# A change to a kernel

A Trainium2 kernel in raw Bass. Each change is traced through the code before it is run; then its result is given, and at the end why.

## The inputs

From the reference program:

~~~python
D_MODEL = 1024
BATCH = 1
SEQ = 256
DEPTH = 2
CHUNK = 64
N_A_LAYERS = DEPTH // 2
N_B_LAYERS = DEPTH - N_A_LAYERS
EPS = 1e-6
MA_HEADS = 8
MA_QK = 64
MA_V = D_MODEL // MA_HEADS
MA_CONV = 4
MA_QK_COLS = 2 * MA_HEADS * MA_QK
MA_PROJ = MA_QK_COLS + 2 * D_MODEL + 2 * MA_HEADS
SB_HEADS = 16
SB_DIM = D_MODEL // SB_HEADS
SB_BLOCK = 128
PEER_HEADS = 8
PEER_NKEYS = 128
PEER_EXPERTS = PEER_NKEYS * PEER_NKEYS
PEER_QDIM = 256
PEER_TOPK = 16
PEER_BLOCK = 128
N_EVEN = (DEPTH + 1) // 2
N_ODD = DEPTH // 2
DIFF_HEADS = 4
DIFF_QK_DIM = 64
DIFF_V_DIM = 2 * DIFF_QK_DIM
ATTN_Q_BLOCK = 128
MOBA_HEADS = 4
MOBA_HEAD_DIM = 128
MOBA_BLOCK = 256
MOBA_TOPK = 3
MOBA_Q_CHUNK = 64
DIFF_QK_W = DIFF_HEADS * 2 * DIFF_QK_DIM
DIFF_V_W = DIFF_HEADS * DIFF_V_DIM
MOBA_W = MOBA_HEADS * MOBA_HEAD_DIM
HY_IN_W = 2 * DIFF_QK_W + DIFF_V_W + 3 * MOBA_W
HY_MIX_W = DIFF_V_W + MOBA_W
GLA_HEADS = 4
GLA_K_W = D_MODEL // 2
GLA_V_W = D_MODEL
GLA_DK = GLA_K_W // GLA_HEADS
LN_EPS = 1e-5
def setup_inputs(seed=0):
    out = dict(first_inputs(seed))
    for name, value in second_inputs(seed + 1).items():
        if name != "x":
            out[name + "_2"] = value
    return out
def setup_inputs(seed=0):
    import zlib
    import numpy as np
    out = dict(_drawn_inputs(seed))
    spreads = {}
    factors = {'ada_b': 3.009,
     'norm_mix_g': 5.918,
     'norm_ffn_g': 4.028,
     'ma_hnorm_g': 7.322,
     'kv_ada_b': 8.0,
     'kv_norm_g': 7.892,
     'k_norm_g': 8.0,
     'sb_q_norm_g': 8.0,
     'diff_lambda_2': 2.998,
     'diff_subln_2': 30.19,
     'gla_b_gate_2': 8.0,
     'gla_norm_2': 26.594}
    for name, (base, spread) in spreads.items():
        noise = np.random.default_rng([zlib.crc32(name.encode()), seed]).standard_normal(out[name].shape)
        drawn = base * np.exp(spread * noise) if base else spread * noise
        out[name] = jnp.asarray(drawn.astype(out[name].dtype))
    for name, factor in factors.items():
        out[name] = (out[name] * factor).astype(out[name].dtype)
    return out
~~~

## The kernel

This version passes the check below. Parts that the changes do not touch are left out, as marked.

~~~python
import math
import numpy as np
import concourse.bass as bass
from concourse import mybir
from concourse.alu_op_type import AluOpType as ALU
from contextlib import ExitStack
D = 1024
T = 256
TB = T // 128
RING = 4
SPLITS = 4
EPS = 1e-6
# ... lines 13 to 27 left out
    BOUNDS.append((_pattern, len(KINDS), len(KINDS) + len(_pattern) * _n))
    for _kind in _pattern * _n:
        (POS if _kind == "s" else ADA_POS).append(len(KINDS))
        KINDS.append(_kind)
ADA_ROWS = len(ADA_POS) // 8
TAIL = 3
SPLIT_TURNS = (0, 1, 2, 4, 5, 6, 7, 8)
NORMS = {"mix0": (0, 0, 1), "ffn0": (1, 3, 4), "kv": (2, 8, 9), "mix1": (3, 6, 7), "ffn1": (4, 11, 12)}
LN_TURNS = {6: 0, 7: 1, 8: 2}
CHUNK_GROUPS = ((0, 1), (1, 2), (2, 4), (4, 6), (6, 8))
GROUPS = len(CHUNK_GROUPS)
OUT_GROUPS = [4 if n == 3 else GROUPS for n in range(9)]
SRC_PARTS = {0: 3, 1: 5, 2: 5, 4: 5}
GATE_ROW = (2, 5, 10, 13)
HEAD, BODY = 28, 24
STEP_AT = [j for j in range(52, 125) if (j - 52) % 8 != 7]
STEPS_BY = [sum(at <= j for at in STEP_AT) for j in range(128)]
# ... lines 45 to 50 stand in the diff
    return 16 * (pos // RING + 1)
def stride(positions, first, step, times):
    d = positions[first + step] - positions[first]
    assert d % RING == 0 and all(positions[first + step * i] == positions[first] + d * i for i in range(times))
    return d
def build(nc, io, out):
    fp32 = mybir.dt.float32
    fp32r = mybir.dt.float32r
    u32 = mybir.dt.uint32
    fp16 = mybir.dt.float16
    ACT = mybir.ActivationFunctionType
    AX = mybir.AxisListType
    pe, act, dve, pool, sp = nc.tensor, nc.scalar, nc.vector, nc.gpsimd, nc.sync
    ctx = ExitStack()
    with ctx:
        def sem(name):
            return ctx.enter_context(nc.semaphore(name))
        def sbuf(name, shape, dtype=fp32):
            return ctx.enter_context(nc.sbuf_tensor(name, shape, dtype))
# ... lines 70 to 76 stand in the diff
        with nc.sbuf_tensor("step_places", [128, 2, 2, 4, 128], fp16) as step_places, nc.sbuf_tensor("pick_parts", [128, 64, 2, 4, 2], fp16) as pr_parts:
            pass
        hidden = sbuf("hidden_split", [128, 3, 2, T], fp32r)
        mods = sbuf("mods", [128, ADA_ROWS, 8])
# ... lines 81 to 92 stand in the diff
        normed_low = arena[:, 0:2 * D].rearrange("p (c t) -> p c t", t=T)
        normed_tok = arena[:, 3 * D:5 * D].rearrange("p (c t) -> p c t", t=T)
        HIGH, REST = 0, 1
        class Place:
            def __init__(self, start=COMMON, end=ROUTE + 768):
                self.at, self.end = start, end
            def __call__(self, *shape, parts=128):
                n = int(np.prod(shape))
                v = arena[0:parts, self.at:self.at + n]
                self.at += n
                assert self.at <= self.end, self.at
                if len(shape) == 2:
                    v = v.rearrange("p (a b) -> p a b", b=shape[1])
                elif len(shape) == 3:
                    v = v.rearrange("p (a b c) -> p a b c", b=shape[1], c=shape[2])
                elif len(shape) == 4:
                    v = v.rearrange("p (a b c d) -> p a b c d", b=shape[1], c=shape[2], d=shape[3])
                return v
        class Chain:
            def __init__(self, eng, name):
                self.eng, self.sem, self.n = eng, sem(name), 0
            def __call__(self, *instructions):
# ... lines 115 to 117 left out
                self.eng.wait_ge(self.sem, self.n)
        after_dve = Chain(dve, "dve_step_done")
# ... lines 120 to 122 left out
        consts_in = sem("consts_in")
# ... lines 124 to 154 left out
        activated_ready = sem("activated_ready")
        product_ready = sem("product_ready")
        halves_summed = sem("wide_halves_summed")
        halves_copied = sem("second_halves_copied")
# ... lines 159 to 172 left out
        def first_of(bank):
            return ps[:, bank, 0:T]
        def second_of(bank):
            return ps[:, bank, T:2 * T]
        def splits_until(eng, n):
            eng.wait_ge(split_ready, n)
        def high(n, i=0, step=1):
# ... lines 180 to 183 left out
            act.activation(wsplit[:, n % SPLITS, HIGH, :], ring[:, slot(POS[n]), :], ACT.Copy).then_inc(high_ready, 1)
# ... lines 185 to 187 left out
        def rest(eng, n, i=0, step=1):
            eng.wait_ge(high_ready, i * step + (n + 1))
            w = wsplit[:, n % SPLITS]
            eng.tensor_tensor(w[:, REST, :], ring[:, slot(POS[n]), :], w[:, HIGH, :].bitcast(fp32), ALU.subtract).then_inc(split_ready, 1)
# ... lines 192 to 196 left out
        def chunk_split(turn, c):
            for m, (first, _) in enumerate(CHUNK_GROUPS):
                if turn is not None and c == first:
# ... lines 200 to 215 left out
        def lin_rows(n0, bank, turn=None, tail=False, split=None, split0=0, between=None, bank_free=None, rows_of=lambda part, c: hTsplit[:, part, c, :]):
# ... lines 217 to 295 left out
        def gate_w_act(src):
            act.activation(gate_w(HIGH), src, ACT.Copy).then_inc(gate_w_high, 1)
# ... lines 298 to 340 left out
        def turn_act(n):
            for c0, c1 in CHUNK_GROUPS:
                act.wait_ge(turned, 4 * n + c0 // 2 + 1)
                act.activation(hTsplit[:, HIGH, c0:c1], turned_group(c0, c1), ACT.Copy).then_inc(turned_out, 1)
# ... lines 345 to 465 left out
        def ln_sum_dve(tb, columns, bank=0):
# ... lines 467 to 472 left out
        def ln_part_dve(tb, half, bank=0):
# ... lines 474 to 481 left out
        def layer_norm_dve(k, done_tiles, n0, bank=0):
# ... lines 483 to 578 left out
        def silu_row_act(bank):
            act.wait_ge(silu_spread, 1)
            act.activation(silu_row[:], ps[:, bank:bank + 2, :].rearrange("p a b -> p (a b)"), ACT.Copy).then_inc(silu_row_ready, 1)
# ... lines 582 to 594 left out
        def gate_down0_sp():
            sp.wait_ge(ada_used, 104)
            gate_in_sp(1, edge_b)
# ... lines 598 to 600 left out
        def gate_peer1_sp():
            sp.wait_ge(pr_built, 2 * STEPS)
            gate_in_sp(3, edge_b)
        def gate_spread_pe(k, bank):
            row = GATE_ROW[k]
            pe.wait_ge(mod_ready, row + 1)
            for c in range(8):
                mm = pe.matmul(ps[:, bank + c // 4, (c % 4) * 128:(c % 4 + 1) * 128], mods[:, row, c:c + 1].broadcast_to([128, 128]), ident[:],
                               start=True, stop=True)
            mm.then_inc(gate_spread, 1)
        def gate_act(k, bank, dst):
            act.wait_ge(gate_spread, 1)
            act.activation(dst, ps[:, bank:bank + 2, :].rearrange("p a b -> p (a b)"), ACT.Copy).then_inc(gate_ready, 1)
        PAIRS = 6
        def up_bank(j):
            return 2 + j if j < 2 else 4 + j % 3
        def up_tile(j):
# ... lines 618 to 624 stand in the diff
                if wait:
                    pe.wait_ge(activated_ready, i * PAIRS + (jbefore + j - 2))
                w = wsplit[:, (n0 + p) % SPLITS]
                for c in range(8):
                    chunk_split(turn, c)
                    if j == n - 1:
                        mm = passes(first_of(up_bank(j)), lambda part: w[:, part, c * 128:(c + 1) * 128], lambda part: hTsplit[:, part, c, :], c == 0, c == 7)
                    else:
                        mm = wide_passes(up_bank(j), lambda part: w[:, part, c * 128:(c + 1) * 128], hTsplit[:, :, c, :], c == 0, c == 7)
                mm.then_inc(tiles_used, 1)
            def down(j, p, i, start):
                split_wait(n0, p, i)
                pe.wait_ge(hidden_ready, i * PAIRS + (jbefore + j + 1))
                w = wsplit[:, (n0 + p) % SPLITS]
                for b in range(TB):
                    for half in range(2):
                        mm = passes(ps[:, 2 * b + half, :], lambda part: hidden[:, j % 3, part, b * 128:(b + 1) * 128],
# ... lines 642 to 649 left out
            def turn(i, first):
                for j in range(PAIRS):
                    up(j + 2, 2 + 2 * j, i, not first or j >= 1)
                    if first and j == 0:
                        pe.wait_ge(activated_ready, jbefore + 2)
                    down(j, 3 + 2 * j, i, first and j == 0)
# ... lines 656 to 664 left out
        def dense_act(n0, n, jbefore, pbefore):
            def split_high(p, i):
                high(n0 + p, i, 2 * PAIRS)
            def second_half(j, i, wait):
# ... lines 669 to 671 left out
                if j == n - 1:
                    act.activation(activated[:, j % 3, :], first_of(up_bank(j)), ACT.Relu).then_inc(halves_copied, 1)
                else:
                    act.activation(activated[:, j % 3, :], second_of(up_bank(j)), ACT.Copy).then_inc(halves_copied, 1)
            def hidden_top(j, i, wait):
# ... lines 677 to 679 left out
                act.activation(hidden[:, j % 3, HIGH, :], activated[:, j % 3, :], ACT.Copy).then_inc(hidden_high, 1)
# ... lines 681 to 701 left out
        def dense_dve(n0, n, jbefore, pbefore, beside):
            def split_rest(p, i):
                rest(dve, n0 + p, i, 2 * PAIRS)
            def summed(j, i):
                dve.wait_ge(halves_copied, i * PAIRS + (halves_before + pbefore + j + 1))
                a = activated[:, j % 3, :]
                dve.tensor_tensor(a, a, first_of(up_bank(j)), ALU.add).then_inc(activated_ready, 1)
# ... lines 709 to 716 left out
            def step(j, splits, i):
                summed(j, i)
# ... lines 719 to 735 left out
            dve.wait_ge(halves_copied, halves_before + pbefore + n)
# ... lines 737 to 739 left out
        acts_early = arena[:, 0:EARLY * T].rearrange("p (t j) -> p t j", j=EARLY)
        acts_late = arena[:, EARLY * T:ROUTE].rearrange("p (t j) -> p t j", j=128 - EARLY)
        activated = edge_a.rearrange("p (a t) -> p a t", a=3)
# ... lines 743 to 778 left out
        def mlstm_pool():
# ... lines 780 to 782 left out
            for dst, src in ((ml_wg, io["ml_wg"]), (ml_bif, io["ml_bif"]), (ml_conv_w, io["ml_conv_w"]), (ml_mask, io["ml_mask"]),
                             (ml_sel, io["ml_sel"]), (ml_pick, io["ml_pick"]), (ml_hnorm, io["ml_hnorm"])):
# ... lines 785 to 879 left out
        def mlstm_act():
# ... lines 881 to 883 left out
            act.activation(ml_gate_w(HIGH), ml_gate_src(), ACT.Copy).then_inc(gate_w_high, 1)
# ... lines 885 to 891 left out
            def tap(c):
                act.wait_ge(tiles_used, ML_T + c + 1)
                act.activation(ml_y[:, c % 2, :], ps[:, QK_BANK[c], 0:T], ACT.Copy, scale=ml_conv_w[:, c, 3:4]).then_inc(ml_tap, 1)
# ... lines 895 to 915 left out
            act.activation(ml_cols, ps[:, 6, 0:16].rearrange("p (a h) -> p a h", a=2), ACT.Copy).then_inc(ml_cols_ready, 1)
# ... lines 917 to 924 left out
            def out_high(h):
# ... lines 926 to 928 left out
                act.activation(mlstm_out(HIGH, h), ml_x[:, h % 2], ACT.Copy).then_inc(ml_xh, 1)
# ... lines 930 to 939 left out
            for tb in range(TB):
                act.activation(ml_v[:, tb], ps[:, 2 * tb:2 * tb + 2, :].rearrange("p a b -> p (a b)"), ACT.Copy).then_inc(ml_v_r, 1)
# ... lines 942 to 965 left out
        def mlstm_dve():
            dve.wait_ge(silu_c_ready, 1)
            for a in range(16):
# ... lines 969 to 977 left out
                elif a == 8:
# ... lines 979 to 981 left out
                elif a == 9:
# ... lines 983 to 1071 left out
                if h == 7:
                    two_out(0)
                rest(dve, ML_T + 18 + h)
                gated(h)
                if h == 5:
                    rstd(0)
            variance(1)
            rest(dve, ML_O + 2)
            two_out(2)
            rstd(1)
            rest(dve, ML_O + 3)
            rest(dve, ML_O + 4)
            two_out(4)
            rest(dve, ML_O + 5)
            two_out(6)
            rest(dve, ML_O + 6)
            scale_dve("ffn0")
# ... lines 1089 to 1095 stand in the diff
        BLOCKS = ((0, 2, 16, 0), (2, 2, 8, 32), (4, 12, 4, 48))
        assert all(any(a0 <= a < a0 + na and b < nb for a0, na, nb, _ in BLOCKS) for a in range(16) for b in range(16) if (a + 1) * (b + 1) <= 16)
        PAIRS_KEPT = 96
        pr_cand, pr_c2 = pr(TB, 8, PAIRS_KEPT), pr(TB, PAIRS_KEPT)
        pr_g, pr_e = pr(TB, 8, 16), pr(TB, 8, 16)
        pr_pos, pr_half = pr(TB, 8, 16).bitcast(u32), pr(2, TB * 128).bitcast(u32)
        pr_halff = ps[:, 0, :].rearrange("p (n a c) -> p n a c", n=2, a=TB)
        pr_eq = pr(2, TB * 128, 16)
        pr_block, pr_mix = pr(3, TB * 128), pr(2, TB * 128)
        pr_shift, pr_mask = pr(TB * 128).bitcast(u32), pr(TB * 128).bitcast(u32)
        pr_sel = pr(2, TB, 128)
        pr_sum = pr(2, TB * 8)
        pr_iota = edge_a[:, 0:64].bitcast(fp16)
        pr_places = edge_a[:, 64:64 + 2 * T].bitcast(fp16).rearrange("p (q n a d) -> p q n a d", n=2, a=4, d=2)
# ... lines 1110 to 1116 stand in the diff
             "onehots_ready", "weighted_onehots_ready", "routing_built", "done_tiles_weighted",
             "routing_kept", "tile_weighted"))
        def step_weights(q):
            return ps[:, q % 3, :].rearrange("p (a j) -> p a j", a=STEP)
        def with_step(j):
            return STEP_AT.index(j) if j in STEP_AT else None
# ... lines 1123 to 1129 stand in the diff
            if not isinstance(i, int):
                return acts_late[:, :, bass.ds(i * BODY + (j - EARLY), 1)].rearrange("p t a -> p (t a)")
            return acts_early[:, :, j] if j < EARLY else acts_late[:, :, j - EARLY]
# ... lines 1133 to 1139 stand in the diff
            tq, tu, td = FIRST[f"peer{l}q"], FIRST[f"up{l}"], FIRST[f"down{l}"]
            turn_pe(turn)
            def score(s):
                pe.wait_ge(pr_q_out, 16 * l + s + 1)
                if s >= 2:
                    pe.wait_ge(pr_s_out, 16 * l + s - 1)
                for tb in range(TB):
                    mm = pe.matmul(ps[:, 2 + s % 2, tb * 128:(tb + 1) * 128], pr_q[:, s % 2, tb * 128:(tb + 1) * 128],
                                   pr_sk[:, s % 2, :], start=True, stop=True)
                mm.then_inc(pr_scored, 1)
            first_two_cols(tq, ps[:, 0, 0:T], ps[:, 1, 0:T], turn)
            pe.wait_ge(pr_par, 32 * (l + 1))
            score(0)
            for s in range(2, 16):
                pe.wait_ge(pr_q_out, 16 * l + s - 1)
                lin_cols(tq + s, ps[:, s % 2, 0:T])
                score(s - 1)
            def up(j):
                if j >= 3:
                    pe.wait_ge(activated_ready, 128 * l + j - 2)
                if j - 3 >= FIRST_STEP:
                    pe.wait_ge(pr_weighted, weighted_count(l, j - 3))
                if wide(j):
# ... lines 1163 to 1169 left out
            def routing(q):
# ... lines 1171 to 1175 left out
                for a in range(STEP):
                    for part in range(2):
                        mm = pe.matmul(ps[:, q % 3, 128 * a:128 * a + 128], step_places[:, q % 2, 0, a, :], step_weights_in[:, q % 2, part, a, :],
# ... lines 1179 to 1223 left out
        def peer_act(l, turn, norm, scaled):
            tq, tu, td = FIRST[f"peer{l}q"], FIRST[f"up{l}"], FIRST[f"down{l}"]
            rms_act(2 * l + 1, tq)
            modulated_turn_act(turn, norm, scaled)
            high(tq + 2)
            def scores_out(s):
                act.wait_ge(pr_scored, 16 * l + s + 1)
                if s >= 2:
                    act.wait_ge(pr_topped, 16 * l + s - 1)
                act.activation(pr_s[:, s % 2], ps[:, 2 + s % 2, 0:T].rearrange("p (a n) -> p a n", a=2), ACT.Copy).then_inc(pr_s_out, 1)
            for s in range(16):
                act.wait_ge(tiles_used, tq + s + 1)
                if s >= 2:
                    act.wait_ge(pr_scored, 16 * l + s - 1)
                act.activation(pr_q[:, s % 2, :], ps[:, s % 2, 0:T], ACT.Copy).then_inc(pr_q_out, 1)
                high(tq + s + 3)
                if s:
# ... lines 1241 to 1247 stand in the diff
                    act.activation(acts(j), acts(j), ACT.Gelu).then_inc(activated_ready, 1)
                    return
                kept, bank = STEP * STEPS_BY[j], ps[:, 4 + j % 3]
                if kept:
                    step = act.activation(bank[:, 0:kept], bank[:, 0:kept], ACT.Gelu)
                if kept < T:
                    step = act.activation(acts(j)[:, kept:T], bank[:, kept:T], ACT.Gelu)
                step.then_inc(activated_ready, 1)
                high(tu + j + 3)
            def hidden_top(j, i=0):
                if not (isinstance(i, int) and j < 3):
                    act.wait_ge(tiles_used, i * BODY + (td + j - 2))
                act.activation(hidden[:, j % 3, HIGH, :], acts(j, i), ACT.Copy).then_inc(hidden_high, 1)
            def hidden_first(j):
                act.wait_ge(pr_routed, STEPS * (l + 1))
                act.wait_ge(pr_built, STEPS * (l + 1))
                hidden_top(j)
            def keep(q):
                act.wait_ge(pr_routed, STEPS * l + q + 1)
                act.activation(acts_late[:, STEP * q:STEP * q + STEP, STEP_AT[q] - EARLY:], step_weights(q)[:, :, STEP_AT[q]:], ACT.Copy).then_inc(pr_kept, 1)
# ... lines 1268 to 1270 left out
            for j in range(128):
# ... lines 1272 to 1280 left out
                if j == HEAD + 3:
                    act.wait_ge(pr_cols_t, l + 1)
                    for n in range(2):
                        src = ps[:, 2, T * n:T * n + T].rearrange("p (q a) -> p q a", a=STEP).unsqueeze(3).broadcast_to([128, STEPS, STEP, 2])
                        act.activation(pr_places[:, :, n], src, ACT.Copy).then_inc(pr_cols_out, 1)
# ... lines 1286 to 1295 left out
                        hidden_top(3 + k, i)
            for j in range(3 + 5 * BODY, 128):
                high(td + j)
                hidden_top(j)
        def peer_dve(l, turn):
            tq, tu, td = FIRST[f"peer{l}q"], FIRST[f"up{l}"], FIRST[f"down{l}"]
            norm_turn_dve(turn, normed_low)
            rests_dve(tq)
            dve.wait_ge(pr_par, 32 * (l + 1))
            def both(f):
                after_dve(*[f(tb) for tb in range(TB)])
            def top16(src, spare, val, idx):
                both(lambda tb: dve.max(val(tb)[:, 0:8], src(tb)))
                both(lambda tb: dve.max_index(idx(tb)[:, 0:8], val(tb)[:, 0:8], src(tb)))
                both(lambda tb: dve.match_replace(spare(tb), val(tb)[:, 0:8], src(tb), -3.0e38))
                both(lambda tb: dve.max(val(tb)[:, 8:16], spare(tb)))
                both(lambda tb: dve.max_index(idx(tb)[:, 8:16], val(tb)[:, 8:16], spare(tb)))
            for s in range(16):
# ... lines 1314 to 1320 stand in the diff
                    last = dve.tensor_tensor(pr_cand[:, tb, :, at:at + na * nb].rearrange("p h (a b) -> p h a b", b=nb),
                                             v[:, :, 0, a0:a0 + na].unsqueeze(3).broadcast_to([128, 8, na, nb]),
                                             v[:, :, 1, 0:nb].unsqueeze(2).broadcast_to([128, 8, na, nb]), ALU.add)
            after_dve(last)
            for h in range(8):
                top16(lambda tb: pr_cand[:, tb, h], lambda tb: pr_c2[:, tb], lambda tb: pr_g[:, tb, h], lambda tb: pr_pos[:, tb, h])
            g = pr_g.rearrange("p a h k -> p (a h) k")
            e = pr_e.rearrange("p a h k -> p (a h) k")
            dve.tensor_tensor(e, g, g[:, :, 0].unsqueeze(2).broadcast_to([128, 16, 16]), ALU.subtract).then_inc(pr_exp_in, 1)
            flat = pr_pos.rearrange("p a h k -> p (a h k)")
            m1, m2, place = pr_block[:, 0], pr_block[:, 1], pr_block[:, 2]
            after_dve(dve.tensor_copy(place, flat))
            after_dve(dve.tensor_scalar(m1, place, float(BLOCKS[1][3]), None, ALU.is_ge), dve.tensor_scalar(m2, place, float(BLOCKS[2][3]), None, ALU.is_ge))
            after_dve(dve.tensor_tensor(pr_mix[:, 0], m1, m2, ALU.add),
                      dve.scalar_tensor_tensor(out=pr_mix[:, 1], in0=m1, scalar=2.0, in1=m2, op0=ALU.mult, op1=ALU.add))
            after_dve(dve.tensor_scalar(pr_shift, pr_mix[:, 0], -1.0, 4.0, ALU.mult, ALU.add),
                      dve.tensor_scalar(pr_mask, pr_mix[:, 1], -4.0, 15.0, ALU.mult, ALU.add))
            after_dve(dve.tensor_tensor(pr_half[:, 0], flat, pr_shift, ALU.logical_shift_right),
                      dve.tensor_tensor(pr_half[:, 1], flat, pr_mask, ALU.bitwise_and))
            after_dve(dve.tensor_copy(pr_halff, pr_half.rearrange("p n (a c) -> p n a c", a=2)))
            first = pr_halff[:, 0].rearrange("p a c -> p (a c)")
            after_dve(dve.scalar_tensor_tensor(out=first, in0=m1, scalar=-2.0, in1=first, op0=ALU.mult, op1=ALU.add))
            after_dve(dve.scalar_tensor_tensor(out=first, in0=m2, scalar=-6.0, in1=first, op0=ALU.mult, op1=ALU.add))
            for n in range(2):
                idx = pr_idxf.rearrange("p t (h a) k -> p t h a k", a=2)[:, :, :, n, :]
                at = pr_halff[:, n].rearrange("p t (h k) -> p t h k", h=8)
                for a in range(16):
                    last = dve.scalar_tensor_tensor(out=pr_eq[:, n, :, a].rearrange("p (t h k) -> p t h k", t=TB, h=8), in0=at, scalar=float(a),
                                                    in1=idx[:, :, :, a].unsqueeze(3).broadcast_to([128, TB, 8, 16]), op0=ALU.is_equal, op1=ALU.mult)
                after_dve(last)
                after_dve(dve.tensor_reduce(pr_sel[:, n].rearrange("p a c -> p (a c)"), pr_eq[:, n], AX.X, ALU.add))
            dve.wait_ge(pr_exp, l + 1)
            after_dve(dve.tensor_reduce(pr_sum[:, 0], e, AX.X, ALU.add))
            after_dve(dve.reciprocal(pr_sum[:, 1], pr_sum[:, 0]))
            dve.tensor_tensor(g, e, pr_sum[:, 1].unsqueeze(2).broadcast_to([128, 16, 16]), ALU.mult).then_inc(pr_chosen, 1)
            def up_rest(j):
                rest(dve, tu + j)
                if HEAD <= j < HEAD + 16 and (j - HEAD) % 2:
# ... lines 1359 to 1365 stand in the diff
                dve.wait_ge(activated_ready, 128 * l + STEP_AT[q])
                early, late = acts_early[:, tokens, :], acts_late[:, tokens, 0:STEP_AT[q] - EARLY]
                dve.tensor_tensor(early, early, g[:, :, 0:EARLY], ALU.mult)
                dve.tensor_tensor(late, late, g[:, :, EARLY:STEP_AT[q]], ALU.mult).then_inc(pr_routed, 1)
            def weigh_tile(j):
                n = STEP * STEPS_BY[j]
                dve.wait_ge(activated_ready, 128 * l + j + 1)
                dve.wait_ge(pr_kept, STEPS * l + STEPS_BY[j])
                place = acts(j)[:, 0:n]
                dve.tensor_tensor(place, place, ps[:, 4 + j % 3, 0:n], ALU.mult).then_inc(pr_weighted, 1)
# ... lines 1376 to 1382 stand in the diff
            def pairs(v):
                return v.unsqueeze(2).broadcast_to([128, STEP, 64, 2])
            def onehots(q):
                if q >= 2:
                    dve.wait_ge(pr_built, STEPS * l + q - 1)
                two_iotas = pr_iota.rearrange("p (j d) -> p j d", d=2).unsqueeze(1).broadcast_to([128, 2 * STEP, 64, 2])
                dve.tensor_tensor(step_places[:, q % 2].rearrange("p n a (j d) -> p (n a) j d", d=2), two_iotas,
                                  pr_places[:, q].rearrange("p n a d -> p (n a) d").unsqueeze(2).broadcast_to([128, 2 * STEP, 64, 2]),
                                  ALU.is_equal).then_inc(pr_places_r, 1)
            def weighted_onehots(q):
                dve.wait_ge(pr_places_r, STEPS * l + q + 1)
                step = dve.tensor_tensor(step_weights_in[:, q % 2].rearrange("p k a (j d) -> p k a j d", d=2),
                                         step_places[:, q % 2, 1].rearrange("p a (j d) -> p a j d", d=2).unsqueeze(1).broadcast_to([128, 2, STEP, 64, 2]),
                                         pr_parts[:, q].unsqueeze(3).broadcast_to([128, 2, STEP, 64, 2]), ALU.mult)
                step.then_inc(pr_parts_r, 1)
            def down_rest(j, i=0):
                if not (isinstance(i, int) and j < 3):
                    rest(dve, td + j, i, BODY)
                else:
                    dve.wait_ge(pr_routed, STEPS * (l + 1))
                dve.wait_ge(hidden_high, i * BODY + (128 * l + j + 1))
                dve.tensor_tensor(hidden[:, j % 3, REST, :], acts(j, i), hidden[:, j % 3, HIGH, :].bitcast(fp32), ALU.subtract).then_inc(hidden_ready, 1)
                if l == 0 and j % 2 == 1 and j < 112:
                    ada_dve(48 + j // 2, edge_b)
            splits_until(dve, tu + HEAD)
            up_rest(HEAD)
            up_rest(HEAD + 1)
            for j in range(HEAD, 129):
                if j + 1 in STEP_AT:
# ... lines 1412 to 1417 stand in the diff
                    weighted_onehots(with_step(j + 1))
                if j >= 127:
# ... lines 1420 to 1426 stand in the diff
            down_rest(2)
            dve.wait_ge(pr_weighted, weighted_count(l, 127))
            looped = 3 * l
            for j in range(3, 3 + (5 - looped) * BODY):
                down_rest(j)
            if looped:
                with dve.Fori(5 - looped, 5) as i:
                    for k in range(BODY):
                        down_rest(3 + k, i)
            for j in range(3 + 5 * BODY, 128):
                down_rest(j)
            if l == 0:
                for later in ("kv", "mix1", "ffn1"):
                    scale_dve(later)
            residual_dve(2 * l + 1, 3 if l else 1, edge_b, td + 128, HY_T if l else SB_T, None if l else 2, scale=1.0 / PICK_SCALE)
        SB_TURNED = 6
        sb = Place()
# ... lines 1444 to 1451 left out
        assert sb.at + 16 * T <= ROUTE
# ... lines 1453 to 1462 left out
        def sb_params_pool():
            pool.wait_ge(src_ready, src_done(2))
            for dst, src in ((sb_pairs, io["sb_pairs"]), (sb_mask, io["sb_mask"]), (sb_g, io["sb_gains"])):
# ... lines 1466 to 1468 left out
        def sb_pe():
# ... lines 1470 to 1483 left out
            for c in range(8):
# ... lines 1485 to 1489 left out
                elif c >= 2:
# ... lines 1491 to 1496 left out
            for c in range(8):
# ... lines 1498 to 1504 left out
                elif c == 2:
# ... lines 1506 to 1539 left out
            def beside_v(c):
                if c == 0:
                    q_sums(7)
                elif c == 1:
                    z(0)
                    z(1)
                elif 3 <= c <= 6:
# ... lines 1547 to 1562 left out
        def sb_act():
# ... lines 1564 to 1583 left out
            for c in range(8):
                act.wait_ge(tiles_used, SB_T + c + 1)
                square(c, c % 2)
                act.activation(sb_kT[:, c, :], ps[:, c % 2, 0:T], ACT.Copy).then_inc(sb_raw, 1)
# ... lines 1588 to 1595 left out
                elif c == 1:
# ... lines 1597 to 1601 left out
                elif c == 2:
# ... lines 1603 to 1605 left out
            for c in range(8):
                act.wait_ge(tiles_used, FIRST["sb_q"] + c + 1)
                square(8 + c, c % 2)
                act.activation(sb_qT[:, c, :], ps[:, c % 2, 0:T], ACT.Copy).then_inc(sb_q_r, 1)
# ... lines 1610 to 1620 left out
            def turned_out_(h):
# ... lines 1622 to 1624 left out
                act.activation(sb_aT[:, h % SB_TURNED], ps[:, h % 2, 0:384], ACT.Copy).then_inc(sb_t_r, 1)
            def out_high(c):
                act.wait_ge(sb_pv, 2 * c + 2)
                act.activation(hTsplit[:, HIGH, c, :], ps[:, 4 + c % 2, 0:T], ACT.Copy).then_inc(sb_oh, 1)
# ... lines 1629 to 1644 left out
            for odd in range(2):
                step = act.activation(sb_v[:, 0, :, odd, 64 * odd:64 * odd + 64], v_rows(0, odd), ACT.Copy)
# ... lines 1647 to 1743 left out
        def hy_params_pool():
            pool.wait_ge(x_ready, 4)
            for dst, src in ((hy_rope, io["hy_rope"]), (hy_swap, io["hy_swap"]), (hy_mask, io["hy_mask"]), (hy_subln, io["diff_subln"]),
                             (hy_lam.rearrange("p a b -> p (a b)"), io["diff_lambda"].partition_broadcast(128))):
                pool.dma_start(dst, src).then_inc(hy_par, 16)
        def hy_pe():
# ... lines 1750 to 1762 left out
            def scores(u):
# ... lines 1764 to 1767 left out
                elif u >= 2:
# ... lines 1769 to 1783 left out
            def values(u):
# ... lines 1785 to 1788 left out
                elif u in (2, 4):
                    pe.wait_ge(ml_out, 8 + u // 2)
                elif u >= 5:
# ... lines 1792 to 1804 left out
            def spread(j):
# ... lines 1806 to 1809 left out
                elif j == 2:
# ... lines 1811 to 1840 left out
            def beside_out(c):
# ... lines 1842 to 1845 left out
                elif c == 1:
                    turn(6)
                elif c == 2:
# ... lines 1849 to 1852 left out
                elif c == 3:
# ... lines 1854 to 1856 left out
                elif c == 4:
# ... lines 1858 to 1861 left out
        def hy_act():
# ... lines 1863 to 1867 left out
            def channels(u, a):
# ... lines 1869 to 1871 left out
                act.activation(hy_x[:, u % 2, a], ps[:, channel_bank(u, a), 0:T], ACT.Copy).then_inc(hy_raw, 1)
# ... lines 1873 to 1885 left out
            def turned_w(u):
# ... lines 1887 to 1889 left out
                act.activation(hy_wT[:, u % 2], ps[:, 3, 0:384], ACT.Copy).then_inc(hy_t_r, 1)
            def outs(u):
# ... lines 1892 to 1894 left out
                if kind == "d":
                    act.activation(hy_o[:, h], o, ACT.Copy)
# ... lines 1897 to 1899 left out
            def out_high(u, src):
                if OUT_AT[u] == 3:
                    act.wait_ge(tiles_used, HY_O)
                act.activation(mlstm_out(HIGH, OUT_AT[u]), src, ACT.Copy).then_inc(ml_xh, 1)
# ... lines 1904 to 1914 left out
            for tb in range(TB):
                act.activation(hy_v[:, tb], ps[:, 2 * tb:2 * tb + 2, :].rearrange("p a b -> p (a b)"), ACT.Copy).then_inc(hy_vr, 1)
# ... lines 1917 to 1945 left out
        def hy_dve():
# ... lines 1947 to 1957 left out
            def rotated(u):
# ... lines 1959 to 1961 left out
                first = dve.tensor_tensor(hy_t[:, 0], hy_x[:, u % 2], cos, ALU.mult)
                dve.wait_ge(hy_rot, u + 1)
                after_dve(first, dve.tensor_tensor(hy_t[:, 1], ps[:, 6, :].rearrange("p (a t) -> p a t", a=2), sin, ALU.mult))
# ... lines 1965 to 2036 left out
            for u in range(3, 8):
# ... lines 2038 to 2047 left out
                elif u == 7:
# ... lines 2049 to 2072 left out
        def ln_pool(k, dst):
# ... lines 2074 to 2077 left out
            for r, name in enumerate(("ln_mix_g", "ln_mix_b") if k % 2 == 0 else ("ln_ffn_g", "ln_ffn_b")):
                pool.dma_start(dst[:, r, :], io[name][k // 2, :].partition_broadcast(128)).then_inc(rows_in, 16)
# ... lines 2080 to 2098 left out
        gl = Place(2 * D, EDGE)
# ... lines 2100 to 2131 left out
        def gla_pool():
            pool.memset(gl_one, 1.0).then_inc(gl_zeroed, 1)
            for dst, src in ((gl_wl, io["gla_low"]), (gl_wu, io["gla_up"]), (gl_bg, io["gla_bg"]), (gl_mask, io["gla_mask"]),
                             (gl_norm, io["gla_norm"])):
                pool.dma_start(dst, src).then_inc(gl_par, 16)
        def gla_pe():
# ... lines 2138 to 2233 left out
            def beside_out(c):
                if c == 0:
                    sums(2)
                elif c == 1:
                    values(3)
                    spread(2)
                elif c == 2:
                    sums(3)
                elif c == 3:
# ... lines 2243 to 2247 left out
        def gla_act():
            act.wait_ge(gl_low_d, 1)
            act.activation(gl_low, ps[0:16, 3, 0:T], ACT.Copy).then_inc(gl_low_r, 1)
# ... lines 2251 to 2256 left out
            def decay(lvl):
                act.wait_ge(gl_dec, lvl + 1)
                if lvl < GLA_LEVELS - 1:
                    first = gla_halves(lvl, gl_kd[:, lvl])[0]
                    act.activation(first, first, ACT.Exp, scale=1.0 / 16)
                second = gla_halves(lvl, gl_qd[:, lvl])[1]
                act.activation(second, second, ACT.Exp, scale=1.0 / 16).then_inc(gl_e, 1)
            def col_out(c):
# ... lines 2265 to 2267 left out
                elif c % 2 == 0:
# ... lines 2269 to 2271 left out
                act.activation(dst, ps[:, 4 + c % 2, 0:T], ACT.Copy, scale=scale).then_inc(gl_cols, 1)
# ... lines 2273 to 2278 left out
            for tb in range(TB):
                act.activation(gl_v[:, tb], ps[:, 2 * tb:2 * tb + 2, :].rearrange("p a b -> p (a b)"), ACT.Copy).then_inc(gl_vr, 1)
# ... lines 2281 to 2290 left out
            def off(h):
# ... lines 2292 to 2294 left out
                act.activation(gl_p[:, h % 2, 1], ps[:, 4, 0:128], ACT.Copy).then_inc(gl_off, 1)
# ... lines 2296 to 2301 left out
            def out_high(h):
                act.wait_ge(ml_x_r, 12 + h + 1)
                for c in (2 * h, 2 * h + 1):
                    if c == 3:
                        act.wait_ge(tiles_used, GL_O)
                    act.activation(mlstm_out(HIGH, c), gl_r[:, c], ACT.Copy).then_inc(ml_xh, 1)
# ... lines 2308 to 2333 left out
        def gla_dve():
# ... lines 2335 to 2418 left out
            def summed(h):
                if h == 3:
                    dve.wait_ge(gl_half_masked, 1)
                if h >= 2:
                    dve.wait_ge(gl_pv, h - 1)
                dve.wait_ge(gl_masked, h + 1)
                after_dve(dve.tensor_tensor(gl_m[:, 0:1024], gl_m[:, 0:1024], gl_m[:, 1024:2048], ALU.add))
                after_dve(dve.tensor_tensor(gl_m[:, 0:512], gl_m[:, 0:512], gl_m[:, 512:1024], ALU.add))
                blocks = gl_p[:, h % 2].rearrange("p (a b) t -> p a b t", b=2)[:, :, 0, :]
                two = gl_m[:, 0:512].rearrange("p (l b t) -> p l b t", l=2, b=2)
                dve.tensor_tensor(blocks, two[:, 0], two[:, 1], ALU.add).then_inc(gl_p_r, 1)
# ... lines 2430 to 2454 left out
            summed(0)
            masked(1)
            summed(1)
# ... lines 2458 to 2461 left out
            summed(2)
# ... lines 2463 to 2474 left out
            summed(3)
# ... lines 2476 to 2492 left out
        def _(eng):
            eng.dma_start(x[:], io["x"]).then_inc(x_in, 16)
            eng.dma_start(c_col, io["c"]).then_inc(c_in, 16)
            for s in range(RING):
                eng.dma_start(ring[:, s, :], io["stream"][s]).then_inc(tile_full[s], 16)
            def refill(pos, i, s_step, a_step, step):
                if KINDS[pos] == "s":
                    eng.wait_ge(split_ready, i * s_step + (POS.index(pos) + 1))
                else:
                    eng.wait_ge(ada_used, i * a_step + (ADA_POS.index(pos) + 1))
                src = io["stream"][pos + RING] if isinstance(i, int) else \
                    io["stream"][bass.ds(i * step + (pos + RING), 1), :, :].rearrange("a p n -> p (a n)")
                eng.dma_start(ring[:, slot(pos), :], src).then_inc(tile_full[slot(pos)], 16)
            beside = {"up0_late": lambda: gate_row_out_sp(1), "down0_late": gate_down0_sp, "sb": lambda: gate_row_out_sp(2), "sb_v": gate_sb_sp,
                      "up1_late": lambda: gate_row_out_sp(3), "down1_end": gate_peer1_sp}
            for (name, _, _), (pattern, lo, hi) in zip(SEGMENTS, BOUNDS):
# ... lines 2509 to 2512 left out
                times = (hi - lo) // period
                s_step, a_step = (pattern.count(kind) * period // len(pattern) for kind in "sa")
                with eng.Fori(0, times) as i:
                    for pos in range(lo, lo + period):
                        refill(pos, i, s_step, a_step, period)
                for pos in range(lo + times * period, hi):
                    refill(pos, 0, s_step, a_step, period)
            by_rows = out.rearrange("b (a p) n -> p (b a) n", p=128)
            eng.wait_ge(x_half, 5)
            eng.dma_start(by_rows[:, 0], x[:, 0]).then_inc(out_done, 16)
            for half in range(2):
                eng.wait_ge(x_ready, 8 + half)
                eng.dma_start(by_rows[:, 1, 512 * half:512 * half + 512], x[:, 1, 512 * half:512 * half + 512]).then_inc(out_done, 16)
            eng.wait_ge(out_done, 16 * 3)
        @block.gpsimd
        def _(eng):
            eng.memset(ones_col, 1.0).then_inc(ones_set, 1)
# ... lines 2530 to 2536 stand in the diff
            mlstm_pool()
            peer_pool(0)
            sb_params_pool()
            rests_pool(SB_T + 3, 21)
            rests_pool(FIRST["sb_out"], 3)
            peer_pool(1)
            hy_params_pool()
            ln_pool(0, rows)
            ln_pool(1, rows)
            gla_zero_pool()
            gla_pool()
            ln_pool(2, rows)
# ... lines 2549 to 2555 stand in the diff
            peer_pe(1, 4)
            hy_pe()
            mlp_pe(0, 6)
            gla_pe()
            mlp_pe(1, 8)
        @block.scalar
        def _(eng):
# ... lines 2563 to 2569 stand in the diff
            peer_act(1, 4, "ffn1", 5)
            hy_act()
            mlp_act(0, 6)
            gla_act()
# ... lines 2574 to 2580 stand in the diff
            sb_dve()
            peer_dve(1, 4)
            hy_dve()
            mlp_dve(0, 6)
            gla_dve()
            mlp_dve(1, 8)
def row_tiles(w):
    n = w.shape[1] // D
    return w.reshape(8, 128, n, D).transpose(2, 0, 1, 3).reshape(-1, 128, D)
def col_tiles(w):
    n = w.shape[1] // 128
    return w.reshape(8, 128, n, 128).transpose(2, 1, 0, 3).reshape(-1, 128, D)
def dense_tiles(up, down):
    n = up.shape[0]
    tiles = np.empty((2 * n, 128, D), up.dtype)
    tiles[0:2] = up[0:2]
    tiles[2:2 * n - 2:2] = up[2:]
    tiles[3:2 * n - 2:2] = down[:n - 2]
# ... lines 2599 to 2604 left out
def constants():
# ... lines 2606 to 2608 left out
    c = {"ident": np.eye(128, dtype=f), "iota": np.broadcast_to(n.astype(f), (128, 128)).copy(), "ones": np.ones((128, 128), f)}
# ... lines 2610 to 2636 left out
def lay_out(a):
# ... lines 2638 to 2660 left out
    io = {
# ... lines 2662 to 2678 left out
    return {k: np.ascontiguousarray(v) for k, v in io.items()} | constants()
def kernel(**inputs):
# ... lines 2681 to 2684 left out
    io = {k: nc.dram_tensor("in_" + k, v.shape, mybir.dt.float32, kind="ExternalInput").ap() for k, v in arrays.items()}
    out = nc.dram_tensor("out", (1, T, D), mybir.dt.float32, kind="ExternalOutput").ap()
    build(nc, io, out)
    r = run_bass_kernel_spmd(nc, [{"in_" + k: v for k, v in arrays.items()}], core_ids=[0])
    return r.results[0]["out"]
~~~

## The check

Each version is built for the chip and then run in the instruction-level simulator with its race detector on. The run must end, and the outputs must be finite and agree with the reference within bounds. A version can fail by a data race, a semaphore race, a deadlock, NaN or inf, wrong values, a read of memory that it has not written, or a refusal by the build. The simulator fills memory that was never written with NaN and refuses most reads of bytes that still belong to an earlier tile. The race detector takes semaphore waits and drains, with what follows from them, as order. Queue order serves between TensorE's matmuls and transposes, except in the row-tile case below; on another engine it does not order a compute instruction's write after an earlier compute instruction's read, whatever the distance. It also counts as data races, when nothing orders them, two engines on one PSUM bank and 32-partition quadrant, reads included; two matmuls from different row tiles of one tiling mode into one bank and quadrant; and two Pool instructions in which different Q7 cores both read or both write the same 16 partitions, the cores being counted from each operand's start partition. A wait on an engine's compute instruction covers its earlier compute instructions. Most reads of SBUF or PSUM bytes last written under another tensor's name are refused, padding included.

## Change 1, to the kernel above

~~~diff
--- before.py
+++ after.py
@@ -45,6 +45,7 @@
 FIRST_STEP = STEP_AT[0]
 EARLY = 51
 EXP_AT = 14
+WIDE = [j for j in range(128) if 30 <= j < 51 or 52 <= j < 92 and j % 2 == 0]
 def slot(pos):
     return pos % RING
 def full(pos):
@@ -70,7 +71,6 @@
         ring = sbuf("weight_ring", [128, RING, D])
         x = sbuf("x", [128, TB, D])
         ident = sbuf("ident", [128, 128])
-        iota = sbuf("iota", [128, 128])
         stat = sbuf("stat", [128, 256])
         wsplit = sbuf("weight_split", [128, SPLITS, 2, D], fp32r)
         hTsplit = sbuf("hT_split", [128, 2, 8, T], fp32r)
@@ -81,12 +81,12 @@
         gains = sbuf("gains", [128, len(NORMS), 8])
         silu_row = sbuf("silu_c_row", [128, D])
         ln_cols = sbuf("ln_columns", [128, 2 * len(LN_TURNS), 8])
-        ROUTE, EDGE = T * 128, T * 128 + 768 + D
+        ROUTE, EDGE = T * 128, T * 128 + 768 + D + 64
         with nc.sbuf_tensor("below_q_input", [128, ROUTE - 16 * T], fp32), nc.sbuf_tensor("q_input_split", [128, 2, 8, T], fp32r) as q_input:
             pass
         arena = sbuf("arena", [128, EDGE])
         ps = ctx.enter_context(nc.psum_tensor("ps", [128, 8, 512], fp32))
-        edge_a, edge_b = arena[:, ROUTE:ROUTE + 768], arena[:, ROUTE + 768:EDGE]
+        edge_a, edge_b = arena[:, ROUTE:ROUTE + 768], arena[:, ROUTE + 768:ROUTE + 768 + D]
         rows = arena[:, 0:3 * D].rearrange("p (r n) -> p r n", r=3)
         tok = arena[:, 3 * D:5 * D].rearrange("p (a n) -> p a n", a=TB)
         COMMON = 5 * D
@@ -618,7 +618,7 @@
             return j if j < 2 else 2 * j - 2
         def split_wait(n0, p, i):
             pe.wait_ge(split_ready, i * (2 * PAIRS) + (n0 + p + 1))
-        halves_before = 42
+        halves_before = 2 * len(WIDE)
         def dense_pe(n0, n, jbefore, turn_n):
             def up(j, p, i, wait, turn=None):
                 split_wait(n0, p, i)
@@ -1089,7 +1089,7 @@
             rest(dve, ML_O + 7)
             residual_dve(0, 0, ml_gate, ML_O + 8, FIRST["peer0q"], 1, bank=4)
         pr = Place(start=EARLY * T, end=ROUTE)
-        pr_sk, pr_iota16 = pr(2, 128), pr(16)
+        pr_sk, pr_iota32 = pr(2, 128), pr(128)
         pr_q, pr_s, pr_s2 = pr(2, T), pr(2, TB, 128), pr(TB, 128)
         pr_val, pr_idxf = pr(TB, 16, 16), pr(TB, 16, 16)
         pr_idx = pr(TB, 16, 16).bitcast(u32)
@@ -1110,7 +1110,8 @@
         STEP = 4
         STEPS = T // STEP
         assert len(STEP_AT) == STEPS and EARLY < FIRST_STEP
-        step_weights_in = edge_b.bitcast(fp16).rearrange("p (r k a j) -> p r k a j", r=2, k=2, a=STEP)
+        second_halves = arena[:, ROUTE + 64 + 2 * T:ROUTE + 64 + 3 * T]
+        step_weights_in = arena[:, ROUTE + 64 + 3 * T:EDGE].bitcast(fp16).rearrange("p (r k a j) -> p r k a j", r=2, k=2, a=STEP)
         (pr_par, pr_q_out, pr_scored, pr_s_out, pr_topped, pr_chosen, pr_exp_in, pr_exp, pr_cols_t, pr_cols_out,
          pr_places_r, pr_parts_r, pr_built, pr_routed, pr_kept, pr_weighted) = (sem("peer_" + s) for s in (
              "params_in", "q_out", "scored", "scores_out", "topped", "chosen", "exp_in_ready", "exp_ready", "cols_turned", "cols_out",
@@ -1123,7 +1124,7 @@
         def weighted_count(l, j):
             return (128 - FIRST_STEP) * l + j - FIRST_STEP + 1
         def wide(j):
-            return 30 <= j < 51
+            return j in WIDE
         def wide_count(l, j):
             return sum(wide(m) for m in range(128)) * l + sum(wide(m) for m in range(j + 1))
         def acts(j, i=0):
@@ -1133,7 +1134,7 @@
         def peer_pool(l):
             pool.wait_ge(src_ready, src_done(4 if l else 1))
             pool.dma_start(pr_sk, io["sub_keys"][l]).then_inc(pr_par, 16)
-            pool.dma_start(pr_iota16, io["iota"][:, 0:16]).then_inc(pr_par, 16)
+            pool.dma_start(pr_iota32, io["iota"]).then_inc(pr_par, 16)
             rests_pool(FIRST[f"peer{l}q"] + 3, 13)
             rests_pool(FIRST[f"up{l}"], HEAD)
         def peer_pe(l, turn):
@@ -1241,7 +1242,10 @@
                     scores_out(s - 1)
             def activate(j):
                 act.wait_ge(tiles_used, tu + j + 1)
-                if wide(j):
+                if wide(j) and j >= FIRST_STEP:
+                    act.activation(second_halves, second_of(4 + j % 3), ACT.Copy).then_inc(halves_copied, 1)
+                    act.wait_ge(halves_summed, wide_count(l, j))
+                elif wide(j):
                     act.activation(acts(j), second_of(4 + j % 3), ACT.Copy).then_inc(halves_copied, 1)
                     high(tu + j + 3)
                     act.wait_ge(halves_summed, wide_count(l, j))
@@ -1314,7 +1318,7 @@
                 dve.wait_ge(pr_s_out, 16 * l + s + 1)
                 top16(lambda tb: pr_s[:, s % 2, tb], lambda tb: pr_s2[:, tb], lambda tb: pr_val[:, tb, s], lambda tb: pr_idx[:, tb, s])
                 dve.memset(stat[:, 253:254], 0.0).then_inc(pr_topped, 1)
-            after_dve(dve.tensor_copy(pr_idxf, pr_idx))
+            after_dve(dve.tensor_copy(pr_iota, pr_iota32), dve.tensor_copy(pr_idxf, pr_idx))
             for tb in range(TB):
                 v = pr_val[:, tb].rearrange("p (h a) k -> p h a k", a=2)
                 for a0, na, nb, at in BLOCKS:
@@ -1359,7 +1363,11 @@
                     ada_dve((104 if l else 40) + (j - HEAD) // 2, edge_b)
             def summed(j):
                 dve.wait_ge(halves_copied, wide_count(l, j))
-                dve.tensor_tensor(acts(j), acts(j), first_of(4 + j % 3), ALU.add).then_inc(halves_summed, 1)
+                first = first_of(4 + j % 3)
+                if j >= FIRST_STEP:
+                    dve.tensor_tensor(first, second_halves, first, ALU.add).then_inc(halves_summed, 1)
+                else:
+                    dve.tensor_tensor(acts(j), acts(j), first, ALU.add).then_inc(halves_summed, 1)
             def weigh(q):
                 g, tokens = step_weights(q), slice(STEP * q, STEP * q + STEP)
                 dve.wait_ge(pr_built, STEPS * l + q + 1)
@@ -1376,7 +1384,6 @@
             def weight_parts():
                 dve.wait_ge(pr_cols_t, l + 1)
                 whole = ps[:, 3, 0:T].rearrange("p (q a) -> p q a", a=STEP).unsqueeze(3).broadcast_to([128, STEPS, STEP, 2])
-                dve.tensor_copy(pr_iota, iota[:])
                 after_dve(dve.tensor_scalar(pr_parts[:, :, 0], whole, PICK_SCALE, None, ALU.mult))
                 after_dve(dve.scalar_tensor_tensor(out=pr_parts[:, :, 1], in0=whole, scalar=PICK_SCALE, in1=pr_parts[:, :, 0], op0=ALU.mult, op1=ALU.subtract))
                 dve.wait_ge(pr_cols_out, 2 * (l + 1))
@@ -1412,6 +1419,8 @@
                     if with_step(j + 1) == 0:
                         weight_parts()
                     onehots(with_step(j + 1))
+                if j - 1 >= FIRST_STEP and wide(j - 1):
+                    summed(j - 1)
                 if j - 1 in STEP_AT:
                     weigh(with_step(j - 1))
                 if j + 1 in STEP_AT:
@@ -1420,7 +1429,7 @@
                     down_rest(j - 127)
                 if j + 2 < 131:
                     up_rest(j + 2)
-                if j < 128 and wide(j):
+                if j < FIRST_STEP and wide(j):
                     summed(j)
                 if j - 1 >= FIRST_STEP:
                     weigh_tile(j - 1)
@@ -2530,7 +2539,6 @@
             eng.memset(rms_eps, EPS).then_inc(ones_set, 1)
             eng.memset(ln_eps, LN_EPS).then_inc(ones_set, 1)
             eng.dma_start(ident[:], io["ident"]).then_inc(consts_in, 16)
-            eng.dma_start(iota[:], io["iota"]).then_inc(consts_in, 16)
             eng.dma_start(mods[:], io["mods"]).then_inc(mods_in, 16)
             eng.dma_start(gains[:], io["gains"]).then_inc(mods_in, 16)
             eng.dma_start(ln_cols[:], io["ln_columns"]).then_inc(mods_in, 16)
@@ -2549,7 +2557,7 @@
             ln_pool(3, rows)
         @block.tensor
         def _(eng):
-            eng.wait_ge(consts_in, 32)
+            eng.wait_ge(consts_in, 16)
             mlstm_pe()
             peer_pe(0, 1)
             sb_pe()
@@ -2563,7 +2571,7 @@
             eng.wait_ge(c_in, 16)
             eng.activation(silu_c, c_col, ACT.Silu).then_inc(silu_c_ready, 1)
             eng.wait_ge(x_in, 16)
-            eng.wait_ge(consts_in, 32)
+            eng.wait_ge(consts_in, 16)
             mlstm_act()
             peer_act(0, 1, "ffn0", 2)
             sb_act()
@@ -2574,7 +2582,7 @@
             mlp_act(1, 8)
         @block.vector
         def _(eng):
-            eng.wait_ge(consts_in, 32)
+            eng.wait_ge(consts_in, 16)
             eng.wait_ge(x_in, 16)
             mlstm_dve()
             peer_dve(0, 1)
~~~

### Trace

1. Hunks in order.
- `WIDE` is added: j = 30..50 plus even j in 52..90.
- SBUF tensor `iota` is removed.
- `EDGE` grows by 64 words, and `edge_b` keeps `ROUTE+768..ROUTE+1792`.
- `halves_before` goes from 42 to `2 * len(WIDE)`.
- `pr_iota16` (16 words) becomes `pr_iota32` (128 words).
- `second_halves` is new, and `step_weights_in` moves.
- `wide(j)` tests membership in `WIDE`.
- The Pool DMA loads all of `io["iota"]`.
- `activate` gains a branch for wide tiles with j >= 52.
- DVE copies `pr_iota` earlier. `summed` gains a PSUM form, issued at trip j+1.
- One DMA on `consts_in` goes, and three waits drop from 32 to 16.

2. Counts. The expression parses as `30 <= j < 51 or (52 <= j < 92 and even)`. That gives 21 + 20 = 41 per layer, so 82 before the dense blocks. The old value of 42 was 2 x 21. `wide_count(l, j)` is computed from `wide`: l=0 gives 1 at j=30, 21 at j=50, 22 at j=52 and 41 at j=90. For l=1 and j=30 it is 42. Each wide tile increments `halves_copied` once and `halves_summed` once. The dense part waits from 82 upward, which matches.

3. Does every wide tile get exactly one `summed`? Tiles 30..50 use `if j < FIRST_STEP and wide(j)` in trip j. Tiles 52..90 use `if j - 1 >= FIRST_STEP and wide(j - 1)` in trips 53..91. Tile 51 is not wide. The order is ascending, so the counts are monotone.

4. Layout.
- `pr_iota` holds `ROUTE+0..64`, and `pr_places` holds +64..+576.
- `second_halves` is +576..+832, which is 256 words for T=256.
- `step_weights_in` is +832..+1856, or 1024 words. That is 2048 fp16, equal to 2x2x4x128.

These four do not overlap. `second_halves` shares +768..+832 with `edge_b`, and `step_weights_in` shares the rest of it.

5. Who else touches `edge_b`? `ada_dve(..., edge_b)` runs from `up_rest` for odd offsets under HEAD+16, so up to j=43. ACT first writes `second_halves` for j=52, after `act.wait_ge(tiles_used, tu + 53)`. PE reached that tile through `split_ready` increments that DVE issued after the scratch work, so the order holds. In the down phase `ada_dve` writes it again. The last `summed` (j=90) is followed by `halves_summed` to ACT, then `activated_ready` back to DVE in `weigh_tile(90)`. PE reads of `step_weights_in` end before `pr_built` reaches STEPS, and every `weigh` waits on that. `gate_peer1_sp` waits `pr_built >= 2 * STEPS`, which needs DVE's last `weighted_onehots`, far after trip 91. The overlap is ordered.

6. Reuse of the single `second_halves` buffer. ACT writes it for 52 and waits `halves_summed >= 22` before moving on. The write for 54 therefore follows DVE's read for 52. The read of 52 follows `halves_copied >= 22`. Both directions close on those waits.

7. PSUM use, with j=52 in bank 4+52%3 = 5. PE fills 512 columns, and ACT copies columns 256..511 after `tiles_used`. DVE then computes `tensor_tensor(first, second_halves, first, ADD)`. That is one PSUM input, one SBUF input and an fp32 PSUM output, legal by the Trainium skill's PSUM page (at most one tensor input from PSUM, 4-byte writes). ACT waits for the sum before Gelu on `bank[:, 0:4]` (kept = 4 x 1) and on `acts(52)[4:256]`. The second Gelu carries the increment, and `weigh_tile(52)` waits on it. PE's `up(55)` waits `activated_ready >= 53` and `pr_weighted` for tile 52. No two engines meet in the bank. Tile 90 in bank 4 behaves alike, with kept = 4 x 35 = 140.

8. Why a separate buffer at all: `keep(q)` writes `acts_late` for later columns, so `acts(j)[0:kept]` holds kept weights. The new branch never writes that part, and the Gelu writes only `kept:T`. The values stay those of the narrow path.

9. Cycle test at DVE trip 53. `onehots` for tile 54 waits on `pr_built` for the routing at tile 52. `summed(52)` then waits for ACT's copy, hence PE's `up(52)`. That tile needs `activated_ready >= 50` and a split issued in trip 50. PE needs nothing from trip 53. Then come `weigh`, `up_rest(55)` and `weigh_tile(52)`. `up_rest(55)` needs `high(tu + 55)`, issued by the tail of `activate(52)`, which needs only `summed(52)`, already issued. This part is free of cycles.

10. Where does ACT run `keep(q)`? It waits on `pr_routed`, from `weigh(q)` in trip `STEP_AT[q]+1`, now behind `summed(STEP_AT[q])` where that tile is wide. If `keep(0)` stood before `activate(52)`, ACT would wait on DVE and DVE on ACT. If `keep(1)` (tile 53) stood after `activate(54)`, then `summed(54)` in trip 55 would sit behind `weigh_tile(53)` in trip 54, which waits for `pr_kept >= 2`: a cycle too. The safe place is between `activate(s)` and `activate(s+1)`. The lines that place the calls are left out, so neither cycle is established. The choice of trip j+1, ahead of `weigh`, fits the safe place.

11. `pr_iota`. It is now written after the score loop. `pr_iota32` is loaded under `pr_par`, which DVE awaits at `32 * (l + 1)`: two DMAs of 16 per layer. The shape [128,128] matches on both sides, and `Place` with one dimension returns [128,128]. Its arena bytes fall under `acts_late` later, but the copy is finished by `after_dve` long before tile 51. Printed peer code between copy and `onehots` writes only `pr_places` and `second_halves` in `edge_a`, both clear of `pr_iota`. Each layer rewrites it, so it need not survive in `edge_a` between layers.

12. The `pr` space: the items sum to 16736 words from 13056, ending at 29792 under 32768. `q_input_split` occupies 28672..32768. The shift by 112 makes `pr_mix` (28224..28736) cross into it. `pr_mix` is written after all 16 scores have been topped, hence after PE's last query tile, and is written before DVE reads it. No stale name is read.

13. Removed `iota`: the load goes and the three waits match one remaining DMA of 16. The only printed reader was the removed copy. SBUF falls by 128 words and rises by 64. `gl = Place(2 * D, EDGE)` only gains room.

14. Weighing. Buffers, counts and bank order all close on printed waits. The riskiest new access is DVE's in-place sum in the PSUM bank, closed by `act.wait_ge(halves_summed, wide_count(l, j))`. The remaining risk is a deadlock through the unseen placement of `keep`. The forecast is a pass.

Verdict before the run: it passes the check (chance of passing: 77 in 100).

### Result

The version passed the check.

## Why change 1 passed

A near version failed with a data race:

~~~text
PsumBankConflict: PSUM bank conflict (core 0): DVE READ(ps) and the earlier PE WRITE(ps) both use PSUM bank 2, partitions 0-31, and nothing orders them: the earlier instruction is PE instruction #12793 and engine DVE is only synchronized with PE instructions through #12768.
Prior Instruction I-16268 :  PE Matmult out=[dt.float32@ps_set+1024:[[4096, 128], [1, 256]]] in=[dt.float32r@hT_split_set+1280:[[4096, 128], [1, 256]], dt.float32r@weight_split_set+1664:[[8192, 128], [1, 128]]] start_tensor_calc=False stop_tensor_calc=False tile_size=(128, 128) tile_position=(0, 0) 
[cut]
~~~

From that version to this one:

~~~diff
--- before.py
+++ after.py
@@ -46,4 +46,5 @@
 EARLY = 51
 EXP_AT = 14
+WIDE = [j for j in range(128) if 30 <= j < 51 or 52 <= j < 92 and j % 2 == 0]
 def slot(pos):
     return pos % RING
@@ -618,5 +619,5 @@
         def split_wait(n0, p, i):
             pe.wait_ge(split_ready, i * (2 * PAIRS) + (n0 + p + 1))
-        halves_before = 42
+        halves_before = 2 * len(WIDE)
         def dense_pe(n0, n, jbefore, turn_n):
             def up(j, p, i, wait, turn=None):
@@ -1124,5 +1125,5 @@
             return (128 - FIRST_STEP) * l + j - FIRST_STEP + 1
         def wide(j):
-            return 30 <= j < 51 or 52 <= j < 92 and j % 2 == 0
+            return j in WIDE
         def wide_count(l, j):
             return sum(wide(m) for m in range(128)) * l + sum(wide(m) for m in range(j + 1))
~~~

The place that could most easily break lies outside the peer code. `halves_copied` is one running semaphore, and the dense DVE code waits on it absolutely: `dve.wait_ge(halves_copied, i * PAIRS + (halves_before + pbefore + j + 1))`. With 21 + 20 = 41 wide tiles per layer, the two peer layers leave it at 82. `halves_before = 2 * len(WIDE)` is 82, so the first dense sum (taking `pbefore` as 0) waits for 83, which is the ACT copy made for that tile.

The near version had the same set of wide tiles but kept 42. Its first such wait was for 43, already met, so DVE could go on to `first_of(up_bank(j))` with no order after PE. The message fits: a DVE read of bank 2, where `up_bank(0)` is 2, against a PE write of 256 columns at `ps_set+1024`. The DVE instruction is not named, so `summed(0, ...)` of the first dense block is the likely reader.

The rule comes from the code (an absolute wait must include all earlier increments) and from the message. The Trainium skill's PSUM page adds that a TensorE write and a VectorE read in one bank and quadrant at once are a hardware error.

Inside the peer code, `act.wait_ge(halves_summed, wide_count(l, j))` orders the reuse of `second_halves`; no run shows its removal.

The trace in hindsight. The forecast was right. Step 2 decided it: 41 wide tiles per layer, 82 in total, and `halves_before` following. Recounted, 21 + 20 = 41 holds.

Step 5 has a false detail: PE reads end before `pr_built` reaches STEPS, "and every `weigh` waits on that". `weigh(q)` waits only for `STEPS * l + q + 1`, so only the last reaches the full count. The down phase is still protected, because it comes after `weigh(63)` in DVE trip 125, whose own wait on `pr_built` is for `STEPS * (l + 1)`.

Step 10 rested on left-out lines for the placement of `keep`. The pass settles that doubt: neither cycle arises. Step 14 ranked the in-place PSUM sum as riskiest, while the near version broke at the count of step 2.

To carry over. When a change adds increments to a semaphore that later code waits on absolutely, recount the base constant of every later phase, even in code the change does not otherwise touch.
